# A change to a kernel

A Trainium2 kernel in raw Bass. Each change is traced through the code before it is run; then its result is given, and at the end why.

## The inputs

From the reference program:

~~~python
D_MODEL = 1024
BATCH = 1
SEQ = 512
DEPTH = 2
HEAD_DIM = 64
A_HEADS = 8
A_KV_HEADS = 2
B_HEADS = 8
B_KV_HEADS = 2
IDX_HEADS = 8
IDX_DIM = 64
WINDOW = 128
BLOCK = 128
TOPK_MAX = 256
ROPE_THETA = 10000.0
D_FF = ((-(-8 * D_MODEL // 3)) + 255) // 256 * 256
ALPHA = (2.0 * DEPTH) ** 0.25
BETA = (8.0 * DEPTH) ** -0.25
A_Q = A_HEADS * HEAD_DIM
A_KV = A_KV_HEADS * HEAD_DIM
B_Q = B_HEADS * HEAD_DIM
B_KV = B_KV_HEADS * HEAD_DIM
I_Q = IDX_HEADS * IDX_DIM
I_K = IDX_DIM
I_W = IDX_HEADS
_PIECES = [A_Q, A_KV, A_KV, B_Q, B_KV, B_KV, I_Q, I_K]
SPLITS = [int(v) for v in np.cumsum(_PIECES)]
D_IN = SPLITS[-1] + I_W
kernel_name = "hybrid_swa_sink_dsa_deepnorm_adaln"
_drawn_inputs = setup_inputs
def setup_inputs(seed: int = 0) -> dict:
    key = jax.random.key(seed)
    ks = jax.random.split(key, 20)
    f32 = jnp.float32
    nrm = lambda k, shape, s: jax.random.normal(k, shape, f32) * s
    x = nrm(ks[0], (BATCH, SEQ, D_MODEL), 1.0)
    c = nrm(ks[1], (BATCH, D_MODEL), 1.0)
    offset = jax.random.randint(ks[2], (BATCH, 1), 0, 1024, dtype=jnp.int32)
    positions = offset + jnp.arange(SEQ, dtype=jnp.int32)[None, :]
    w_ada = nrm(ks[3], (DEPTH, D_MODEL, 6 * D_MODEL), 0.5 * D_MODEL ** -0.5)
    b_ada = nrm(ks[4], (DEPTH, 6 * D_MODEL), 0.01)
    col_scale = np.ones((D_IN,), np.float32)
    col_scale[SPLITS[1]:SPLITS[2]] = BETA
    col_scale[SPLITS[4]:SPLITS[5]] = BETA
    w_in = nrm(ks[5], (DEPTH, D_MODEL, D_IN), D_MODEL ** -0.5) * jnp.asarray(col_scale)
    attn_sinks = nrm(ks[6], (DEPTH, A_HEADS), 1.0)
    g_a = 1.0 + nrm(ks[7], (DEPTH, A_Q), 0.02)
    g_b = 1.0 + nrm(ks[8], (DEPTH, B_Q), 0.02)
    w_o = nrm(ks[9], (DEPTH, A_Q + B_Q, D_MODEL), BETA * (A_Q + B_Q) ** -0.5)
    ln1_g = 1.0 + nrm(ks[10], (DEPTH, D_MODEL), 0.02)
    ln1_b = nrm(ks[11], (DEPTH, D_MODEL), 0.02)
    w_gate = nrm(ks[12], (DEPTH, D_MODEL, D_FF), D_MODEL ** -0.5)
    w_up = nrm(ks[13], (DEPTH, D_MODEL, D_FF), D_MODEL ** -0.5)
    w_down = nrm(ks[14], (DEPTH, D_FF, D_MODEL), BETA * D_FF ** -0.5)
    ln2_g = 1.0 + nrm(ks[15], (DEPTH, D_MODEL), 0.02)
    ln2_b = nrm(ks[16], (DEPTH, D_MODEL), 0.02)
    return {"x": x, "c": c, "positions": positions, "w_ada": w_ada, "b_ada": b_ada,
            "w_in": w_in, "attn_sinks": attn_sinks, "g_a": g_a, "g_b": g_b, "w_o": w_o,
            "ln1_g": ln1_g, "ln1_b": ln1_b, "w_gate": w_gate, "w_up": w_up, "w_down": w_down,
            "ln2_g": ln2_g, "ln2_b": ln2_b}
def setup_inputs(seed=0):
    import zlib
    import numpy as np
    out = dict(_drawn_inputs(seed))
    spreads = {}
    factors = {'attn_sinks': 4.013, 'g_a': 6.032, 'g_b': 5.72}
    for name, (base, spread) in spreads.items():
        noise = np.random.default_rng([zlib.crc32(name.encode()), seed]).standard_normal(out[name].shape)
        drawn = base * np.exp(spread * noise) if base else spread * noise
        out[name] = __import__('jax').numpy.asarray(drawn.astype(out[name].dtype))
    for name, factor in factors.items():
        out[name] = (out[name] * factor).astype(out[name].dtype)
    return out
~~~

## The kernel

This version passes the check below. Parts that the changes do not touch are left out, as marked.

~~~python
from contextlib import ExitStack
import numpy as np
import concourse.bass as bass
from concourse import mybir
F32 = mybir.dt.float32
F32R = mybir.dt.float32r
I32 = mybir.dt.int32
ALU = mybir.AluOpType
ACT = mybir.ActivationFunctionType
P = 128
D_MODEL, SEQ, DEPTH = 1024, 512, 2
HD = 64
HEADS = 8
KV_HEADS = 2
PAIRS = HEADS // KV_HEADS
TOPK = min(256, SEQ // 4)
D_FF = ((-(-8 * D_MODEL // 3)) + 255) // 256 * 256
ALPHA = (2.0 * DEPTH) ** 0.25
LN_EPS, RMS_EPS = 1e-5, 1e-6
ROPE_THETA = 10000.0
T = SEQ // P
KD = D_MODEL // P
HALF = D_MODEL // 2
FC = D_FF // P
FG = (12, FC - 12)
PW = 1024
CW = (512, 328, 512, 256, 512)
CK = (2, 2, 2, 4, 2)
CP = tuple(KD // k for k in CK)
C0P = tuple(sum(CP[:c]) for c in range(5))
WO_P = sum(CP)
GU_P = (WO_P + 8, WO_P + 8 + 2 * FG[0] + FG[0])
DN_P = (GU_P[0] + 2 * FG[0], GU_P[1] + 2 * FG[1])
NP = DN_P[1] + FG[1]
RING = 4
assert NP % RING == 0 and NP == 92 and D_MODEL == 1024 and SEQ == 512
PHASES = [(C0P[c], CP[c]) for c in range(5)] + [(WO_P, 4), (WO_P + 4, 4)]
# ... lines 38 to 56 stand in the diff
NEG = -1.0e38
def keys_of(unit):
    kind, t = unit
    lo = max(t - 1, 0) * P if kind == "A" else 0
    return lo, (t + 1) * P
def build_trunk(nc, x, c_col, positions, inv_freq, weights, w_ada, b_ada, ln_col, ln_row, sinks, g_col, out):
    with ExitStack() as ctx:
        def sb(name, shape, dt=F32, on=ctx):
            return on.enter_context(nc.sbuf_tensor(name, shape, dt))
        def sem(name):
            return ctx.enter_context(nc.semaphore(name))
        bank = [ctx.enter_context(nc.psum_tensor(f"bank{i}", [P, 512], F32)) for i in range(8)]
        w_raw = sb("w_raw", [P, RING, PW])
        w_hi = sb("w_hi", [P, RING, PW], F32R)
        w_lo = sb("w_lo", [P, RING, PW], F32R)
        xs = sb("xs", [P, T, D_MODEL])
        hT_hi = sb("hT_hi", [P, KD, SEQ], F32R)
        hT_lo = sb("hT_lo", [P, KD, SEQ], F32R)
        scratch = sb("scratch", [P, PW])
# ... lines 76 to 82 left out
        band = sb("band", [P, 2 * P])
# ... lines 84 to 90 left out
        gcol = sb("gcol", [P, DEPTH, 2, 4])
        nsink = sb("nsink", [P, DEPTH, HEADS])
        stats = sb("stats", [P, T, 2, 6])
        mean_var = sb("mean_var", [P, T, 2])
# ... lines 95 to 100 stand in the diff
        recip = sb("recip", [P, 2, HEADS])
        top8 = sb("top8", [P, T, 8])
# ... lines 103 to 110 stand in the diff
            pT = sb("pT", [P, PT_RING, 512], on=att)
            y = sb("y", [P, 2, 512], on=att)
        rel = pq[:, 0]
        prob = pq[:, 1]
# ... lines 115 to 132 left out
        hi_ready = sem("hi_ready")
        lo_ready = sem("lo_ready")
        piece_used = sem("piece_used")
        tile_done = sem("tile_done")
        x_transposed = sem("x_transposed")
        coef_ready = sem("coef_ready")
        h_scaled_dve = sem("h_scaled_dve")
        h_scaled_act = sem("h_scaled_act")
# ... lines 141 to 146 stand in the diff
        idx_scored = sem("idx_scored")
        relu_done = sem("relu_done")
        idx_acc = sem("idx_acc")
# ... lines 150 to 157 left out
        av_done = sem("av_done")
        rs_asked = sem("rs_asked")
# ... lines 160 to 166 stand in the diff
        xhat_ready = sem("xhat_ready")
        affine_done = sem("affine_done")
# ... lines 169 to 180 left out
        rope_table = sem("rope_table")
        def converted(l, p):
# ... lines 183 to 188 stand in the diff
            if t < T - 1:
                eng.wait_ge(tile_done, l * 33 + 3 * q + t + 1)
            else:
                eng.wait_ge(piece_used, used(l, PHASES[q][0] + PHASES[q][1] - 1))
# ... lines 193 to 198 left out
        def at_chunk(l, c, t):
            return 20 * l + 4 * c + t + 1
        def at_head(l, u, h):
            return 64 * l + 8 * u + h + 1
        def at_unit(l, u):
            return 8 * l + u + 1
        def at_z(l, q, t):
            return 24 * l + 4 * (q - WO0) + t + 1
        def rs_index(l, r):
            return 16 * l + r
# ... lines 209 to 301 left out
        def _(pe):
            nc.tensor.sem_inc(piece_used, RING)
            def wait_piece(l, p):
                pe.wait_ge(hi_ready, converted(l, p))
                pe.wait_ge(lo_ready, converted(l, p))
            def split_product(dst, a_hi, a_lo, b_hi, b_lo, first, last):
                pe.matmul(dst, a_hi, b_hi, start=first, stop=False)
                pe.matmul(dst, a_hi, b_lo, start=False, stop=False)
                return pe.matmul(dst, a_lo, b_hi, start=False, stop=last)
# ... lines 311 to 374 left out
            def project_first(l):
                p0, n = PHASES[0]
                for pair in range(2):
                    for j in range(n):
# ... lines 379 to 381 left out
                        for t in (2 * pair, 2 * pair + 1):
# ... lines 383 to 386 left out
                            rows = slice(t * P, (t + 1) * P)
                            for kk in range(CK[0]):
                                k = j * CK[0] + kk
                                cols = slice(kk * CW[0], (kk + 1) * CW[0])
                                m = split_product(bank[BANKS[0] + t][:], hT_hi[:, k, rows], hT_lo[:, k, rows],
                                                  w_hi[:, s, cols], w_lo[:, s, cols], k == 0, k == KD - 1)
                            if t == T - 1:
                                m.then_inc(piece_used, 1)
                            elif j == n - 1:
                                m.then_inc(tile_done, 1)
                        if pair == 0 and j == 1:
                            transpose_x(2 * l, T - 1, 4)
            def project(l, c, j0, j1):
                def wait_tile(t):
                    if c == 1:
                        pe.wait_ge(h_scaled_dve, scaled_dve(2 * l, T - 1))
                        pe.wait_ge(h_scaled_act, at_tile(2 * l, T - 1))
# ... lines 404 to 410 stand in the diff
                elif c == 2:
# ... lines 412 to 421 stand in the diff
                m.then_inc(qk_transposed, 1)
            def index_scores(l):
                for i, t in enumerate(IDX_TILES):
                    for h in range(HEADS):
                        n = 24 * l + 8 * i + h
                        if i == 0 and h < 4:
                            pe.wait_ge(qk_ready, at_chunk(l, 1, T - 1))
# ... lines 429 to 431 left out
                        pe.matmul(bank[4 + h % 4][:, 0:(t + 1) * P], qT[g:g + HD, 0, h // 2, t * P:(t + 1) * P],
                                  kT[g:g + HD, 0, 0:(t + 1) * P], start=True, stop=True).then_inc(idx_scored, 1)
            def head_scores(l, u, h):
                kind, t = UNITS[u]
                lo, hi = keys_of(UNITS[u])
# ... lines 437 to 450 stand in the diff
                pe.wait_ge(probs, at_head(l, u, h))
                if before := back(u, h, 2):
                    wait_pT(pe, l, *before)
                n = 8 * u + h
                for b in range((hi - lo) // P):
# ... lines 456 to 458 left out
            def head_values(l, u, h):
                kind, t = UNITS[u]
                lo, hi = keys_of(UNITS[u])
                wait_pT(pe, l, u, h)
                if h == 0:
# ... lines 464 to 498 stand in the diff
                def wait_turn(j, i):
                    pe.wait_ge(hi_ready, i * 4 + converted(l, GU_P[g] + j))
                    pe.wait_ge(lo_ready, i * 4 + converted(l, GU_P[g] + j))
                    pe.wait_ge(gate_read if j % 2 == 0 else gu_ready, i * 2 + (gu_before(l, g) + j // 2 + 1))
                def product(j, cols):
# ... lines 504 to 573 left out
            for l in range(DEPTH):
# ... lines 575 to 582 left out
                project(l, 2, 2, 4)
                project(l, 3, 0, 2)
                for t in range(T):
# ... lines 586 to 592 stand in the diff
                    wait_pT(pe, l, 7, 6)
# ... lines 594 to 596 left out
                def wait_wo0(t):
                    pe.wait_ge(yT_lo, at_unit(l, 7))
# ... lines 599 to 613 left out
                for t in range(T):
                    finish_tile(l, WO1, t, hT_hi, hT_lo, wait_wo1)
                    if t == 0:
                        pe.wait_ge(z_done, at_z(l, WO0, T - 1))
# ... lines 618 to 626 left out
        def _(act):
            conv = [0]
            def convert(l, upto):
                while conv[0] < min(l * NP + upto, DEPTH * NP):
# ... lines 631 to 637 stand in the diff
                act.wait_ge(x_transposed, at_tile(stage, t))
# ... lines 639 to 641 left out
                if t == 0 and stage % 2 == 1:
                    act.wait_ge(yT_lo, at_unit(stage // 2, 7))
# ... lines 644 to 652 left out
                convert(stage // 2, upto)
                act.wait_ge(h_scaled_act, at_tile(stage, t))
                act.wait_ge(h_scaled_dve, scaled_dve(stage, t))
                nc.scalar.activation(hT_hi[:, :, t * P:(t + 1) * P],
# ... lines 657 to 663 stand in the diff
                    elif l > 0 and c == 0:
                        act.wait_ge(qk_transposed, at_chunk(l - 1, 4, t))
                    elif l > 0:
                        act.wait_ge(p_transposed, 64 * l)
                    nc.scalar.activation(pq[:, (c // 2) % 2, t, :], src[:], ACT.Copy).then_inc(proj_evac, 1)
                elif c == 1:
                    if l > 0:
                        act.wait_ge(qk_transposed, at_chunk(l - 1, 3, t))
                    for d in range(2):
# ... lines 673 to 684 stand in the diff
                    act.wait_ge(idx_scored, 24 * (l + 1))
                n = (4, 2, 4, 1, 4)[c]
                cols = slice(t * P, (t + 1) * P)
                if c in (1, 3):
                    dst = kT[:, 0:2, cols] if c == 1 else kT[:, 2:3, cols]
                else:
                    dst = qT[:, (c // 2) % 2, :, cols]
                nc.scalar.activation(dst, bank[qk_bank(c, t)][:, 0:n * P].rearrange("p (j s) -> p j s", j=n), ACT.Copy)\
                    .then_inc(qk_ready, 1)
            def relu(l, i, h):
                n = 24 * l + 8 * i + h
                act.wait_ge(idx_scored, n + 1)
                if 8 * i + h >= P_RING:
                    act.wait_ge(idx_acc, n - P_RING + 1)
# ... lines 699 to 703 left out
            def exponential(l, u, h):
                lo, hi = keys_of(UNITS[u])
# ... lines 706 to 708 left out
                nc.scalar.activation(p, p, ACT.Exp, scale=-1.0, bias=nmax[:, u % 2, h:h + 1],
                                     accum_out=rowsum[:, u % 2, h:h + 1]).then_inc(probs, 1)
            def copy_p(l, u, h):
                lo, hi = keys_of(UNITS[u])
                act.wait_ge(p_transposed, at_head(l, u, h))
                if before := back(u, h, PT_RING):
                    act.wait_ge(av_done, at_head(l, *before))
                nc.scalar.activation(pT[:, h % PT_RING, 0:hi - lo], bank[6 + h % 2][:, 0:hi - lo], ACT.Copy)\
                    .then_inc(pT_act, 1)
# ... lines 718 to 732 stand in the diff
                        if h == 7 and UNITS[u][0] == "A":
                            sink_weight(l, u)
                    if 0 <= i - LAG_T < 64:
# ... lines 736 to 749 stand in the diff
                s0 = slot(l, p0)
                with act.Fori(0, FG[g] // 2) as i:
                    for f in range(2):
                        act.wait_ge(piece_used, i * 4 + used(l, p0 + 2 * f))
                        nc.scalar.activation(silu_g[:, f, :], bank[GU_BANK[g] + 2 * f][:], ACT.Silu)\
                            .then_inc(gate_read, 1)
                        for j in (2 * f + 4, 2 * f + 5):
                            s = (s0 + j) % RING
                            act.wait_ge(raw_in[s], i * 16 + 16 * ((l * NP + p0 + j) // RING + 1))
                            act.wait_ge(piece_used, i * 4 + (l * NP + p0 + j + 1))
                            nc.scalar.activation(w_hi[:, s, :], w_raw[:, s, :], ACT.Copy).then_inc(hi_ready, 1)
# ... lines 761 to 777 left out
            for l in range(DEPTH):
# ... lines 779 to 794 left out
                for t in range(T):
                    evacuate(l, 3, t)
                convert(l, C0P[4] + 3)
                for t in range(T):
                    copy_qk(l, 2, t)
# ... lines 800 to 807 stand in the diff
                for t in range(2):
# ... lines 809 to 823 left out
        def _(dve):
# ... lines 825 to 827 left out
            def step(ins):
                steps[0] += 1
                ins.then_inc(dve_step, 1)
                dve.wait_ge(dve_step, steps[0])
            def convert(l, upto):
# ... lines 833 to 840 stand in the diff
                    n = g * KD + k
# ... lines 842 to 844 left out
            def ada_piece(n, k, g):
# ... lines 846 to 849 left out
                if k == 0:
                    if g >= 2:
                        dve.wait_ge(mod_reduced, g - 1)
                    nc.vector.tensor_scalar(ada_acc[:, g % 2, :], ada_w[:, n % RING, :], cc[:, 1, 0:1], None,
                                            ALU.mult).then_inc(ada_used, 1)
# ... lines 855 to 863 left out
            def h_coefficients(stage):
                l, second = stage // 2, stage % 2
                sh, sc = mod[:, 6 * l + 3 * second, :], mod[:, 6 * l + 3 * second + 1, :]
                nc.vector.scalar_tensor_tensor(out=hcoef[:, stage, 0, :], in0=sc, scalar=1.0,
                                               in1=lnc[:, stage, 0, :], op0=ALU.add, op1=ALU.mult)
                step(nc.vector.scalar_tensor_tensor(out=hcoef[:, stage, 1, :], in0=sc, scalar=1.0,
                                                    in1=lnc[:, stage, 1, :], op0=ALU.add, op1=ALU.mult))
                nc.vector.tensor_tensor(hcoef[:, stage, 1, :], hcoef[:, stage, 1, :], sh, ALU.add)\
                    .then_inc(coef_ready, 1)
                dve.wait_ge(coef_ready, stage + 1)
# ... lines 874 to 880 stand in the diff
                nc.vector.tensor_tensor(scratch[:].rearrange("p (k s) -> p k s", k=KD),
                                        ident[:].unsqueeze(1).to_broadcast([P, KD, P]),
                                        mod[:, g, :].unsqueeze(2).to_broadcast([P, KD, P]), ALU.mult)\
# ... lines 884 to 906 left out
            def rope(l, c, t):
# ... lines 908 to 921 left out
                nc.vector.tensor_tensor(v, a, b, ALU.add).then_inc(roped, 1)
            def add_index_head(l, i, h):
                t = IDX_TILES[i]
                w = (t + 1) * P
                n = 24 * l + 8 * i + h
# ... lines 927 to 937 stand in the diff
                    own = scores[:, SC_AT[t] + t * P:SC_AT[t] + w]
                    step(nc.vector.tensor_tensor(own, own, band[:, P:2 * P], ALU.add))
            def top_rounds(r0, r1):
                for r in range(r0, r1):
                    for t in IDX_TILES:
                        sc = scores[:, SC_AT[t]:SC_AT[t] + (t + 1) * P]
                        steps[0] += 1
                        if r > 0:
                            dve.wait_ge(dve_step, steps[0] - 3)
                        nc.vector.max(top8[:, t, :], sc).then_inc(dve_step, 1)
                    for t in IDX_TILES:
                        sc = scores[:, SC_AT[t]:SC_AT[t] + (t + 1) * P]
                        steps[0] += 1
                        dve.wait_ge(dve_step, steps[0] - 3)
                        nc.vector.match_replace(out=sc, in_to_replace=top8[:, t, :], in_values=sc, imm_value=TAKEN)\
# ... lines 953 to 960 stand in the diff
                n = 8 * u + h
                dve.wait_ge(scored, at_head(l, u, h))
                if n >= P_RING:
                    dve.wait_ge(p_transposed, at_head(l, u, h) - P_RING)
                else:
                    dve.wait_ge(qk_transposed, at_chunk(l, 2, T - 1))
                if h == 0 and u >= 2:
                    dve.wait_ge(probs, at_head(l, u - 2, 7))
                if kind == "A":
# ... lines 970 to 978 stand in the diff
                lo, hi = keys_of(UNITS[u])
                dve.wait_ge(p_transposed, at_head(l, u, h))
                if before := back(u, h, PT_RING):
                    dve.wait_ge(av_done, at_head(l, *before))
                nc.vector.tensor_copy(pT[:, h % PT_RING, 0:hi - lo], bank[6 + h % 2][:, 0:hi - lo]).then_inc(pT_dve, 1)
# ... lines 984 to 987 left out
            def norm_y(l, u):
                kind, t = UNITS[u]
# ... lines 990 to 992 left out
                if kind == "A":
                    dve.wait_ge(sink_exp, 4 * l + u + 1)
                    step(nc.vector.tensor_tensor(es[:, b, :], rowsum[:, b, :], es[:, b, :], ALU.add))
                    total = es[:, b, :]
                step(nc.vector.reciprocal(recip[:, b, :], total))
# ... lines 998 to 1037 stand in the diff
                cols = slice(half * HALF, (half + 1) * HALF)
                wait_phase(dve, l, q, t)
                nc.vector.tensor_tensor(ztmp[:], bank[BANKS[q] + t][:], gt_row[:, cols], ALU.mult)\
# ... lines 1041 to 1045 left out
                if q in (WO0, WO1, DN10, DN11):
                    steps[0] += 1
                    nc.vector.bn_stats(stats[:, t, half, :], xs[:, t, cols]).then_inc(dve_step, 1)
# ... lines 1049 to 1133 left out
            def rope_signs():
# ... lines 1135 to 1137 left out
                nc.vector.tensor_scalar(sin_t[:, :, 0:32], s, -1.0, None, ALU.mult)
                nc.vector.tensor_copy(sin_t[:, :, 32:64], s)
# ... lines 1140 to 1175 stand in the diff
                s0 = slot(l, p0)
                with_ada = (l, g) == (0, 0)
                def low_half(i, j):
                    s = (s0 + j) % RING
                    dve.wait_ge(hi_ready, i * 4 + converted(l, p0 + j))
                    nc.vector.tensor_tensor(w_lo[:, s, :], w_raw[:, s, :], w_hi[:, s, :].bitcast(F32),
                                            ALU.subtract).then_inc(lo_ready, 1)
# ... lines 1183 to 1235 left out
            for l in range(DEPTH):
# ... lines 1237 to 1252 left out
                convert(l, C0P[2] + 2)
                for t in range(T):
                    rope(l, 1, t)
                convert(l, C0P[2] + 3)
# ... lines 1257 to 1265 stand in the diff
                convert(l, C0P[4] + 1)
                for t in range(T):
                    rope(l, 2, t)
# ... lines 1269 to 1278 stand in the diff
                    take_mod(3, 4)
                gate_diagonal(l, 0)
# ... lines 1281 to 1345 left out
        cols = slice(half * HALF, (half + 1) * HALF)
# ... lines 1347 to 1377 left out
    rows = np.stack([np.stack([g, b]) for l in range(DEPTH)
                     for g, b in ((ln1_g[l], ln1_b[l]), (ln2_g[l], ln2_b[l]))])
    before = np.concatenate([np.stack([one, zero])[None], rows[:-1]])
# ... lines 1381 to 1403 left out
~~~

## The check

Each version is built for the chip and then run in the instruction-level simulator with its race detector on. The run must end, and the outputs must be finite and agree with the reference within bounds. A version can fail by a data race, a semaphore race, a deadlock, NaN or inf, wrong values, a read of memory that it has not written, or a refusal by the build. The simulator fills memory that was never written with NaN and refuses most reads of bytes that still belong to an earlier tile.

## Change 1, to the kernel above

~~~diff
--- before.py
+++ after.py
@@ -38,19 +38,25 @@
 for _g in range(2):
     PHASES += [(DN_P[_g], FG[_g] // 2), (DN_P[_g] + FG[_g] // 2, FG[_g] // 2)]
 WO0, WO1, DN00, DN01, DN10, DN11 = range(5, 11)
-BANKS = {0: 0, 1: 4, 2: 0, 3: 0, 4: 0, WO0: 0, WO1: 4, DN00: 0, DN01: 4, DN10: 4, DN11: 0}
+BANKS = {0: 0, 1: 4, 2: 0, 3: 0, WO0: 0, WO1: 4, DN00: 0, DN01: 4, DN10: 4, DN11: 0}
 GU_BANK = (4, 0)
-UNITS = [("A", t) for t in range(T)] + [("B", 0), ("B", 3), ("B", 2), ("B", 1)]
+UNITS = [("A", t) for t in range(T)] + [("B", 0), ("B", 1), ("B", 3), ("B", 2)]
 IDX_TILES = (3, 2, 1)
-SC_AT = (0, 128, 384, 768)
-SC_W = 1280
+SC_AT = (None, 0, 256, 640)
+SC_W = 1152
 P_RING = 4
-S_BANKS = (3, 4, 5)
+S_BANKS = (3, 4)
+QB_BANK = 5
 PT_RING = 4
 DVE_HEADS = (3, 7)
 LAG_T, LAG_V = 3, 5
-ROPE_AT, QB_AT = (1, 3, 5, 7), (5, 7, 9, 11)
-LAG_NORM, LAG_SCALE, LAG_Y, LAG_GAIN, LAG_HI, LAG_LO = 6, 7, 9, 10, 11, 12
+LAG_NORM, LAG_ROOT, LAG_SCALE, LAG_Y, LAG_SPLIT = 6, 7, 8, 9, 10
+QB_STEPS = tuple(1 + 7 * n // 3 for n in range(T * CP[4]))
+ROPE_AT = tuple(QB_STEPS[CP[4] * t + CP[4] - 1] + 2 for t in range(T))
+QB_AT = tuple(r + 3 for r in ROPE_AT)
+WO_AT = (42, 47, 52, 57)
+MASKS_AT = 40
+EARLY_ROUNDS = 5
 SH1, SC1, GT1, SH2, SC2, GT2 = range(6)
 TAKEN = -3.3e38
 CUT = -3.1e38
@@ -95,6 +101,7 @@
         rs_in = sb("rs_in", [P, 32])
         rs_out = sb("rs_out", [P, 32])
         minus_half = sb("minus_half", [P, 1])
+        mean_sq = sb("mean_sq", [P, 2, 1])
         rowsum = sb("rowsum", [P, 2, HEADS])
         nmax = sb("nmax", [P, 2, HEADS])
         es = sb("es", [P, 2, HEADS])
@@ -103,8 +110,9 @@
         with ExitStack() as att:
             pq = sb("pq", [P, 2, T, 512], on=att)
             pk = sb("pk", [P, T, 256], on=att)
-            v_b = sb("v_b", [P, T, P + HEADS], on=att)
-            v_a = sb("v_a", [P, T, P], on=att)
+            v_b = sb("v_b", [P, T, P + HD], on=att)
+            v_a = sb("v_a", [P, T, P + HD], on=att)
+            wi = sb("wi", [P, T, HEADS], on=att)
             qT = sb("qT", [P, 2, PAIRS, SEQ], on=att)
             kT = sb("kT", [P, 3, SEQ], on=att)
             scores = sb("scores", [P, SC_W], on=att)
@@ -141,6 +149,8 @@
         h_hi = sem("h_hi")
         h_lo = sem("h_lo")
         proj_evac = sem("proj_evac")
+        y_normed = sem("y_normed")
+        y_squared = sem("y_squared")
         roped = sem("roped")
         qk_transposed = sem("qk_transposed")
         qk_ready = sem("qk_ready")
@@ -160,7 +170,6 @@
         rs_done = sem("rs_done")
         y_ready = sem("y_ready")
         y_transposed = sem("y_transposed")
-        y_scaled = sem("y_scaled")
         yT_hi = sem("yT_hi")
         yT_lo = sem("yT_lo")
         z_done = sem("z_done")
@@ -183,6 +192,10 @@
             return l * NP + p + 1
         def used(l, p):
             return RING + l * NP + p + 1
+        def gained(p):
+            l, j = p // NP, (p % NP - WO_P) % 4
+            return [(slice(kk * 512, (kk + 1) * 512), gcol[:, l, j // 2, (2 * j + kk) % 4:(2 * j + kk) % 4 + 1])
+                    for kk in range(2)]
         def slot(l, p):
             return (l * NP + p) % RING
         def wait_phase(eng, l, q, t):
@@ -404,7 +417,16 @@
                     else:
                         pe.wait_ge(proj_evac, at_chunk(l, (None, None, 0, 2, 3)[c], t))
                 accumulate(l, c, j0, j1, hT_hi, hT_lo, CK[c], CW[c], wait_tile)
-            def transpose_qk(l, c, t):
+            def wait_bank2(l, before):
+                kind, n = before
+                if kind == "y":
+                    pe.wait_ge(yT_hi, at_unit(l, n))
+                    pe.wait_ge(yT_lo, at_unit(l, n))
+                elif kind == "qb":
+                    pe.wait_ge(qk_ready, at_chunk(l, 4, n))
+                else:
+                    pe.wait_ge(proj_evac, at_chunk(l, 3, T - 1))
+            def transpose_qk(l, c, t, before=None):
                 pe.wait_ge(roped, at_chunk(l, c, t))
                 if c == 0:
                     pe.wait_ge(proj_evac, at_chunk(l, 1, t))
@@ -412,10 +434,8 @@
                     pe.wait_ge(relu_done, 24 * (l + 1))
                 elif c < 4:
                     pe.wait_ge(qk_ready, at_chunk(l, c - 1, t))
-                elif t == 0:
-                    pe.wait_ge(proj_evac, at_chunk(l, 4, 2))
-                else:
-                    pe.wait_ge(qk_ready, at_chunk(l, 4, t - 1))
+                else:
+                    wait_bank2(l, before)
                 for j in range((4, 2, 4, 1, 4)[c]):
                     src = pk[:, t, j * P:(j + 1) * P] if c in (1, 3) else pq[:, (c // 2) % 2, t, j * P:(j + 1) * P]
                     m = pe.transpose(bank[qk_bank(c, t)][:, j * P:(j + 1) * P], src, ident[:])
@@ -437,14 +457,14 @@
                 n = 8 * u + h
                 if n < len(S_BANKS):
                     pe.wait_ge(qk_ready, at_chunk(l, 3, T - 1))
-                    pe.wait_ge(proj_evac, at_chunk(l, 4, T - 1))
+                    pe.wait_ge(proj_evac, at_chunk(l, 3, T - 1))
                 else:
                     pe.wait_ge(masked, at_head(l, u, h) - len(S_BANKS))
-                if (u, h) == (4, 0):
-                    pe.wait_ge(qk_ready, at_chunk(l, 4, T - 1))
+                if kind == "B" and h == 0:
+                    pe.wait_ge(qk_ready, at_chunk(l, 4, t))
                 g = 64 * (h % 2)
                 q, k = (1, 2) if kind == "A" else (0, 1)
-                pe.matmul(bank[S_BANKS[n % 3]][:, 0:hi - lo], qT[g:g + HD, q, h // 2, t * P:(t + 1) * P],
+                pe.matmul(bank[S_BANKS[n % len(S_BANKS)]][:, 0:hi - lo], qT[g:g + HD, q, h // 2, t * P:(t + 1) * P],
                           kT[g:g + HD, k, lo:hi], start=True, stop=True).then_inc(scored, 1)
             def transpose_p(l, u, h):
                 lo, hi = keys_of(UNITS[u])
@@ -464,35 +484,55 @@
                     if u >= 2:
                         pe.wait_ge(y_ready, at_unit(l, u - 2))
                     else:
-                        pe.wait_ge(proj_evac, at_chunk(l, 4, T - 1))
+                        pe.wait_ge(proj_evac, at_chunk(l, 3, T - 1))
                 v = v_a if kind == "A" else v_b
                 g = 64 * (h % 2)
                 nb = (hi - lo) // P
+                w = P if h < HEADS - 1 else HD
                 for b in range(nb):
-                    m = pe.matmul(bank[u % 2][:, h * HD:(h + 1) * HD], pT[:, h % PT_RING, b * P:(b + 1) * P],
-                                  v[:, lo // P + b, g:g + HD], start=b == 0, stop=b == nb - 1)
+                    m = pe.matmul(bank[u % 2][:, h * HD:h * HD + w], pT[:, h % PT_RING, b * P:(b + 1) * P],
+                                  v[:, lo // P + b, g:g + w], start=b == 0, stop=b == nb - 1)
                 m.then_inc(av_done, 1)
-            def transpose_y(l, u):
+            def transpose_y(l, u, before):
                 pe.wait_ge(y_ready, at_unit(l, u))
-                if u == 0:
-                    pe.wait_ge(qk_ready, at_chunk(l, 4, T - 1))
-                else:
-                    pe.wait_ge(y_scaled, at_unit(l, u - 1))
+                wait_bank2(l, before)
                 for j in range(4):
                     m = pe.transpose(bank[2][:, j * P:(j + 1) * P], y[:, u % 2, j * P:(j + 1) * P], ident[:])
                 m.then_inc(y_transposed, 1)
+            def project_qb(l, t, j):
+                p = PHASES[4][0] + j
+                if t == 0:
+                    wait_piece(l, p)
+                if j == 0 and t > 0:
+                    pe.wait_ge(proj_evac, at_chunk(l, 4, t - 1))
+                rows = slice(t * P, (t + 1) * P)
+                s = slot(l, p)
+                for kk in range(CK[4]):
+                    k = j * CK[4] + kk
+                    cols = slice(kk * CW[4], (kk + 1) * CW[4])
+                    m = split_product(bank[QB_BANK][:], hT_hi[:, k, rows], hT_lo[:, k, rows],
+                                      w_hi[:, s, cols], w_lo[:, s, cols], k == 0, k == KD - 1)
+                if t == T - 1:
+                    m.then_inc(piece_used, 1)
+                elif j == CP[4] - 1:
+                    m.then_inc(tile_done, 1)
             def attention(l):
+                in_bank2 = ("chunk", 3)
                 for i in range(64 + LAG_Y):
                     if i < 64:
                         head_scores(l, i // 8, i % 8)
                     if 0 <= i - LAG_T < 64:
                         transpose_p(l, (i - LAG_T) // 8, (i - LAG_T) % 8)
+                    if i in QB_STEPS:
+                        project_qb(l, QB_STEPS.index(i) // CP[4], QB_STEPS.index(i) % CP[4])
                     if 0 <= i - LAG_V < 64:
                         head_values(l, (i - LAG_V) // 8, (i - LAG_V) % 8)
                     if i in QB_AT:
-                        transpose_qk(l, 4, QB_AT.index(i))
+                        transpose_qk(l, 4, QB_AT.index(i), in_bank2)
+                        in_bank2 = ("qb", QB_AT.index(i))
                     if (i - LAG_Y) % 8 == 7 and i > LAG_Y:
-                        transpose_y(l, (i - LAG_Y) // 8)
+                        transpose_y(l, (i - LAG_Y) // 8, in_bank2)
+                        in_bank2 = ("y", (i - LAG_Y) // 8)
             def gate_up(l, g):
                 s0 = slot(l, GU_P[g])
                 b0 = GU_BANK[g]
@@ -586,7 +626,6 @@
                     transpose_qk(l, 2, t)
                 for t in range(T):
                     transpose_qk(l, 3, t)
-                project(l, 4, 0, 4)
                 attention(l)
                 if l == 0:
                     pe.wait_ge(masked, at_head(l, 7, 7))
@@ -631,7 +670,13 @@
                     p = conv[0]
                     act.wait_ge(raw_in[p % RING], 16 * (p // RING + 1))
                     act.wait_ge(piece_used, p + 1)
-                    nc.scalar.activation(w_hi[:, p % RING, :], w_raw[:, p % RING, :], ACT.Copy).then_inc(hi_ready, 1)
+                    if WO_P <= p % NP < WO_P + 8:
+                        for cols, gain in gained(p):
+                            m = nc.scalar.activation(w_hi[:, p % RING, cols], w_raw[:, p % RING, cols], ACT.Copy,
+                                                     scale=gain)
+                    else:
+                        m = nc.scalar.activation(w_hi[:, p % RING, :], w_raw[:, p % RING, :], ACT.Copy)
+                    m.then_inc(hi_ready, 1)
                     conv[0] += 1
             def build_h(stage, t, b0, upto):
                 act.wait_ge(coef_ready, stage + 1)
@@ -657,7 +702,7 @@
                                      scratch[:].rearrange("p (k s) -> p k s", k=KD), ACT.Copy).then_inc(h_hi, 1)
             def evacuate(l, c, t):
                 wait_phase(act, l, c, t)
-                src = bank[BANKS[c] + t]
+                src = bank[QB_BANK if c == 4 else BANKS[c] + t]
                 if c in (0, 2, 4):
                     if c == 4:
                         act.wait_ge(idx_acc, 24 * (l + 1))
@@ -673,12 +718,14 @@
                         nc.scalar.activation(pk[:, t, d * HD:(d + 1) * HD], src[:, 0:HD], ACT.Copy)
                     nc.scalar.activation(pk[:, t, P:2 * P], src[:, HD:HD + P], ACT.Copy)
                     nc.scalar.activation(v_b[:, t, 0:P], src[:, HD + P:HD + 2 * P], ACT.Copy)
-                    nc.scalar.activation(v_b[:, t, P:P + HEADS], src[:, HD + 2 * P:HD + 2 * P + HEADS], ACT.Copy,
+                    nc.scalar.activation(v_b[:, t, P:P + HD], src[:, HD + P:2 * HD + P], ACT.Copy)
+                    nc.scalar.activation(wi[:, t, :], src[:, HD + 2 * P:HD + 2 * P + HEADS], ACT.Copy,
                                          scale=HEADS ** -0.5 * HD ** -0.5).then_inc(proj_evac, 1)
                 else:
                     act.wait_ge(qk_transposed, at_chunk(l, 1, t))
                     nc.scalar.activation(pk[:, t, 0:P], src[:, 0:P], ACT.Copy)
-                    nc.scalar.activation(v_a[:, t, :], src[:, P:2 * P], ACT.Copy).then_inc(proj_evac, 1)
+                    nc.scalar.activation(v_a[:, t, 0:P], src[:, P:2 * P], ACT.Copy)
+                    nc.scalar.activation(v_a[:, t, P:P + HD], src[:, P:P + HD], ACT.Copy).then_inc(proj_evac, 1)
             def copy_qk(l, c, t):
                 act.wait_ge(qk_transposed, at_chunk(l, c, t))
                 if c == 4 and t == 0:
@@ -718,15 +765,24 @@
             def sink_weight(l, u):
                 act.wait_ge(sink_diff, 4 * l + u + 1)
                 nc.scalar.activation(es[:, u % 2, :], es[:, u % 2, :], ACT.Exp).then_inc(sink_exp, 1)
+            def square_y(l, u):
+                act.wait_ge(y_normed, at_unit(l, u))
+                nc.scalar.activation(bank[u % 2][:], y[:, u % 2, :], ACT.Square, scale=512 ** -0.5,
+                                     accum_out=mean_sq[:, u % 2, :]).then_inc(y_squared, 1)
+            def scale_y(l, u):
+                n = rs_index(l, u)
+                act.wait_ge(rs_done, n + 1)
+                act.wait_ge(y_squared, at_unit(l, u))
+                nc.scalar.activation(y[:, u % 2, :], y[:, u % 2, :], ACT.Copy, scale=rs_out[:, n:n + 1])\
+                    .then_inc(y_ready, 1)
             def split_y(l, u):
                 kind, t = UNITS[u]
-                act.wait_ge(y_scaled, at_unit(l, u))
+                act.wait_ge(y_transposed, at_unit(l, u))
                 k0 = 0 if kind == "A" else 4
                 nc.scalar.activation(hT_hi[:, k0:k0 + 4, t * P:(t + 1) * P],
-                                     scratch[:, (u % 2) * 512:(u % 2 + 1) * 512].rearrange("p (k s) -> p k s", k=4),
-                                     ACT.Copy).then_inc(yT_hi, 1)
+                                     bank[2][:].rearrange("p (k s) -> p k s", k=4), ACT.Copy).then_inc(yT_hi, 1)
             def attention(l):
-                for i in range(64 + LAG_HI):
+                for i in range(64 + LAG_SPLIT):
                     if i < 64:
                         exponential(l, i // 8, i % 8)
                         u, h = i // 8, i % 8
@@ -736,14 +792,15 @@
                         u, h = (i - LAG_T) // 8, (i - LAG_T) % 8
                         if not on_dve(u, h):
                             copy_p(l, u, h)
+                    if i - 1 in QB_STEPS[CP[4] - 1::CP[4]]:
+                        evacuate(l, 4, QB_STEPS.index(i - 1) // CP[4])
                     if i in QB_AT:
                         copy_qk(l, 4, QB_AT.index(i))
-                    if (i - LAG_HI) % 8 == 7 and i > LAG_HI:
-                        split_y(l, (i - LAG_HI) // 8)
-                    if i == 40:
-                        convert(l, WO_P + 2)
-                    if i == 56:
-                        convert(l, WO_P + 4)
+                    for lag, part in ((LAG_NORM, square_y), (LAG_SCALE, scale_y), (LAG_SPLIT, split_y)):
+                        if (i - lag) % 8 == 7 and i > lag:
+                            part(l, (i - lag) // 8)
+                    if i in WO_AT:
+                        convert(l, WO_P + WO_AT.index(i) + 1)
             def feed(l, g):
                 p0 = GU_P[g]
                 f0 = gu_before(l, g)
@@ -800,8 +857,6 @@
                 for t in range(T):
                     copy_qk(l, 3, t)
                 convert(l, C0P[4] + 4)
-                for t in range(T):
-                    evacuate(l, 4, t)
                 attention(l)
                 for t in range(T):
                     convert(l, WO_P + 4 + t + 1)
@@ -833,8 +888,16 @@
                 while conv[0] < min(l * NP + upto, DEPTH * NP):
                     p = conv[0]
                     dve.wait_ge(hi_ready, p + 1)
-                    nc.vector.tensor_tensor(w_lo[:, p % RING, :], w_raw[:, p % RING, :],
-                                            w_hi[:, p % RING, :].bitcast(F32), ALU.subtract).then_inc(lo_ready, 1)
+                    if WO_P <= p % NP < WO_P + 8:
+                        for cols, gain in gained(p):
+                            m = nc.vector.scalar_tensor_tensor(out=w_lo[:, p % RING, cols],
+                                                               in0=w_raw[:, p % RING, cols], scalar=gain,
+                                                               in1=w_hi[:, p % RING, cols].bitcast(F32),
+                                                               op0=ALU.mult, op1=ALU.subtract)
+                    else:
+                        m = nc.vector.tensor_tensor(w_lo[:, p % RING, :], w_raw[:, p % RING, :],
+                                                    w_hi[:, p % RING, :].bitcast(F32), ALU.subtract)
+                    m.then_inc(lo_ready, 1)
                     conv[0] += 1
             def ada_group(g, k0=0, k1=KD):
                 for k in range(k0, k1):
@@ -874,7 +937,7 @@
             def gate_diagonal(l, which):
                 g = 6 * l + (GT1, GT2)[which]
                 if which == 0:
-                    dve.wait_ge(yT_lo, at_unit(l, 7))
+                    dve.wait_ge(roped, at_chunk(l, 4, T - 1))
                 else:
                     dve.wait_ge(h_lo, at_tile(2 * l + 1, T - 1))
                 step(nc.vector.tensor_scalar(mod[:, g, :], mod[:, g, :], 1.0, None, ALU.add))
@@ -927,11 +990,11 @@
                 dve.wait_ge(relu_done, n + 1)
                 part = rel[:, (8 * i + h) % P_RING, 0:w]
                 sc = scores[:, SC_AT[t]:SC_AT[t] + w]
-                wi = v_b[:, t, P + h:P + h + 1]
+                weight = wi[:, t, h:h + 1]
                 if h == 0:
-                    nc.vector.tensor_scalar(sc, part, wi, None, ALU.mult).then_inc(idx_acc, 1)
-                else:
-                    nc.vector.scalar_tensor_tensor(out=sc, in0=part, scalar=wi, in1=sc, op0=ALU.mult, op1=ALU.add)\
+                    nc.vector.tensor_scalar(sc, part, weight, None, ALU.mult).then_inc(idx_acc, 1)
+                else:
+                    nc.vector.scalar_tensor_tensor(out=sc, in0=part, scalar=weight, in1=sc, op0=ALU.mult, op1=ALU.add)\
                         .then_inc(idx_acc, 1)
                 dve.wait_ge(idx_acc, n + 1)
                 if h == HEADS - 1:
@@ -953,8 +1016,7 @@
                             .then_inc(dve_step, 1)
             def top_masks():
                 dve.wait_ge(dve_step, steps[0])
-                nc.vector.tensor_copy(scores[:, 0:P], band[:, P:2 * P])
-                step(nc.vector.tensor_scalar(scores[:, P:SC_W], scores[:, P:SC_W], CUT, NEG, ALU.is_gt, ALU.mult))
+                step(nc.vector.tensor_scalar(scores[:], scores[:], CUT, NEG, ALU.is_gt, ALU.mult))
             def mask_scores(l, u, h):
                 kind, t = UNITS[u]
                 lo, hi = keys_of(UNITS[u])
@@ -970,9 +1032,9 @@
                     mask = band[:] if t > 0 else band[:, P:2 * P]
                     start = nsink[:, l, h:h + 1]
                 else:
-                    mask = scores[:, SC_AT[t]:SC_AT[t] + hi - lo]
+                    mask = scores[:, SC_AT[t]:SC_AT[t] + hi - lo] if t > 0 else band[:, P:2 * P]
                     start = 3.0e38
-                nc.vector.tensor_tensor_reduce(out=prob[:, n % P_RING, 0:hi - lo], in0=bank[S_BANKS[n % 3]][:, 0:hi - lo],
+                nc.vector.tensor_tensor_reduce(out=prob[:, n % P_RING, 0:hi - lo], in0=bank[S_BANKS[n % len(S_BANKS)]][:, 0:hi - lo],
                                                in1=mask, scale=-(HD ** -0.5), scalar=start, op0=ALU.add,
                                                op1=ALU.min, accum_out=nmax[:, u % 2, h:h + 1]).then_inc(masked, 1)
             def copy_p(l, u, h):
@@ -998,40 +1060,21 @@
                 dve.wait_ge(av_done, at_head(l, u, 7))
                 if u >= 2:
                     dve.wait_ge(y_transposed, at_unit(l, u - 2))
-                step(nc.vector.tensor_tensor(y[:, b, :].rearrange("p (h d) -> p h d", h=HEADS),
-                                             bank[b][:].rearrange("p (h d) -> p h d", h=HEADS),
-                                             recip[:, b, :].unsqueeze(2).to_broadcast([P, HEADS, HD]), ALU.mult))
-                if u >= 2:
-                    dve.wait_ge(yT_hi, at_unit(l, u - 2))
-                    dve.wait_ge(yT_lo, at_unit(l, u - 2))
-                else:
-                    dve.wait_ge(roped, at_chunk(l, 4, T - 1))
+                nc.vector.tensor_tensor(y[:, b, :].rearrange("p (h d) -> p h d", h=HEADS),
+                                        bank[b][:].rearrange("p (h d) -> p h d", h=HEADS),
+                                        recip[:, b, :].unsqueeze(2).to_broadcast([P, HEADS, HD]), ALU.mult)\
+                    .then_inc(y_normed, 1)
+            def ask_root(l, u):
                 n = rs_index(l, u)
-                step(nc.vector.tensor_tensor_reduce(out=scratch[:, b * 512:(b + 1) * 512], in0=y[:, b, :],
-                                                    in1=y[:, b, :], scale=1.0, scalar=0.0, op0=ALU.mult,
-                                                    op1=ALU.add, accum_out=mean_var[:, 0, 0:1]))
-                nc.vector.tensor_scalar(rs_in[:, n:n + 1], mean_var[:, 0, 0:1], 1.0 / 512, RMS_EPS, ALU.mult,
-                                        ALU.add).then_inc(rs_asked, 1)
-            def scale_y(l, u):
-                n = rs_index(l, u)
-                dve.wait_ge(rs_done, n + 1)
-                nc.vector.tensor_scalar(y[:, u % 2, :], y[:, u % 2, :], rs_out[:, n:n + 1], None, ALU.mult)\
-                    .then_inc(y_ready, 1)
-            def gain_y(l, u):
-                kind, _ = UNITS[u]
-                g = gcol[:, l, 0 if kind == "A" else 1, :]
-                dve.wait_ge(y_transposed, at_unit(l, u))
-                dst = scratch[:, (u % 2) * 512:(u % 2 + 1) * 512].rearrange("p (k s) -> p k s", k=4)
-                nc.vector.tensor_tensor(dst, bank[2][:].rearrange("p (k s) -> p k s", k=4),
-                                        g.unsqueeze(2).to_broadcast([P, 4, P]), ALU.mult).then_inc(y_scaled, 1)
+                dve.wait_ge(y_squared, at_unit(l, u))
+                nc.vector.tensor_scalar(rs_in[:, n:n + 1], mean_sq[:, u % 2, :], RMS_EPS, None, ALU.add)\
+                    .then_inc(rs_asked, 1)
             def split_y(l, u):
                 kind, t = UNITS[u]
                 k0 = 0 if kind == "A" else 4
                 dve.wait_ge(yT_hi, at_unit(l, u))
                 cols = slice(t * P, (t + 1) * P)
-                nc.vector.tensor_tensor(hT_lo[:, k0:k0 + 4, cols],
-                                        scratch[:, (u % 2) * 512:(u % 2 + 1) * 512]
-                                        .rearrange("p (k s) -> p k s", k=4),
+                nc.vector.tensor_tensor(hT_lo[:, k0:k0 + 4, cols], bank[2][:].rearrange("p (k s) -> p k s", k=4),
                                         hT_hi[:, k0:k0 + 4, cols].bitcast(F32), ALU.subtract).then_inc(yT_lo, 1)
             def residual(l, q, t, first):
                 half = (q - WO0) % 2
@@ -1140,36 +1183,30 @@
                 nc.vector.tensor_copy(cos_t[:, :, 0:32], c)
                 step(nc.vector.tensor_copy(cos_t[:, :, 32:64], c))
             def attention(l):
-                rounds = TOPK // 8
-                done = [9]
-                def rounds_to(n):
-                    top_rounds(done[0], n)
-                    done[0] = n
-                for i in range(64 + LAG_LO):
+                done = EARLY_ROUNDS
+                for i in range(64 + LAG_SPLIT):
                     if i < 64:
                         u, h = i // 8, i % 8
-                        if i == 32:
-                            rounds_to(rounds)
-                            top_masks()
                         mask_scores(l, u, h)
                         if h == 7 and UNITS[u][0] == "A":
                             sink_difference(l, u)
-                        if i % 4 == 3 and 8 <= i < 32:
-                            rounds_to(9 + (i - 3) // 4)
+                    if i < MASKS_AT:
+                        upto = EARLY_ROUNDS + (TOPK // 8 - EARLY_ROUNDS) * (i + 1) // MASKS_AT
+                        top_rounds(done, upto)
+                        done = upto
+                        if i == MASKS_AT - 1:
+                            top_masks()
                     if 0 <= i - LAG_T < 64:
                         u, h = (i - LAG_T) // 8, (i - LAG_T) % 8
                         if on_dve(u, h):
                             copy_p(l, u, h)
                     if i in ROPE_AT:
                         rope(l, 4, ROPE_AT.index(i))
-                    for lag, part in ((LAG_NORM, norm_y), (LAG_SCALE, scale_y), (LAG_GAIN, gain_y),
-                                      (LAG_LO, split_y)):
+                    for lag, part in ((LAG_NORM, norm_y), (LAG_ROOT, ask_root), (LAG_SPLIT, split_y)):
                         if (i - lag) % 8 == 7 and i > lag:
                             part(l, (i - lag) // 8)
-                    if i == 40:
-                        convert(l, WO_P + 2)
-                    if i == 56:
-                        convert(l, WO_P + 4)
+                    if i in WO_AT:
+                        convert(l, WO_P + WO_AT.index(i) + 1)
             def feed(l, g):
                 p0 = GU_P[g]
                 f0 = gu_before(l, g)
@@ -1257,9 +1294,9 @@
                 for i in range(len(IDX_TILES)):
                     for h in range(HEADS):
                         add_index_head(l, i, h)
+                convert(l, C0P[3])
                 if l == 0:
                     ada_group(3, 4, KD)
-                convert(l, C0P[3])
                 top_rounds(0, 1)
                 convert(l, C0P[3] + 1)
                 top_rounds(1, 2)
@@ -1269,10 +1306,9 @@
                 convert(l, C0P[4] + 2)
                 for t in range(T):
                     rope(l, 3, t)
-                convert(l, C0P[4] + 3)
-                top_rounds(2, 4)
+                top_rounds(2, 3)
                 convert(l, C0P[4] + 4)
-                top_rounds(4, 9)
+                top_rounds(3, EARLY_ROUNDS)
                 attention(l)
                 if l == 0:
                     take_mod(2, 7)
~~~

### Trace

1. The diff, in order.
   - Constants: `BANKS` loses 4, `UNITS` becomes A0-3, B0, B1, B3, B2. `SC_AT`/`SC_W` are repacked, `S_BANKS=(3, 4)`, `QB_BANK=5`, and there are new lags and step tables.
   - SBUF: `mean_sq` and `wi` are new; `v_a` and `v_b` become 192 wide.
   - Semaphores: `y_normed` and `y_squared` are added, `y_scaled` is removed. `gained(p)` is new.
   - PE: `wait_bank2` guards bank 2; `head_scores` alternates two banks; `head_values` is 128 wide; `project_qb` runs inside `attention`.
   - ACT: the wo pieces get the gain; chunk 4 is evacuated from bank 5; `square_y`, `scale_y` and `split_y` read or write banks 0-2 and `y`; the loop order changes.
   - DVE: gained `w_lo`, `gate_diagonal` wait, `wi` as index weight, `top_masks` without a copy, `norm_y`/`ask_root`/`split_y`, top-k rounds spread over 40 steps, and `ada_group(3, 4, KD)` after `convert(l, C0P[3])`.

2. Step tables. `CP[4]` is 4, so n runs 0..15 and `1 + 7 * n // 3` gives 1,3,5,8 / 10,12,15,17 / 19,22,24,26 / 29,31,33,36. `ROPE_AT` is 10,19,28,38. `QB_AT` is 13,22,31,41. ACT evacuates when i-1 is 8, 17, 26 or 36, so at 9, 18, 27, 37, each before its rope.

3. `SC_AT`: tile 1 takes 0..256, tile 2 takes 256..640, tile 3 takes 640..1152, exactly `SC_W`. Tile 0's `None` is never sliced, because `if t > 0 else band[:, P:2 * P]` selects the band. Unit 5 (B1) masks first at i=40, and `top_masks` runs at the end of i=39. Rounds: `5 + 11*(i+1)//40` reaches 16 at i=39, which is `TOPK // 8` for TOPK=128. Each `dve_step` wait of `steps[0] - 3` is at least as late as the same tile's previous step when other steps intervene.

4. `head_values`: head 0 writes columns 0..128 from `v[.., 0:128]`; head 1 writes 64..192 from `v[.., 64:192]`; head 7 writes 448..512. Does the extra half spoil a result? Head h+1 starts with `start=b == 0` over exactly those columns, and the Trainium skill (PSUM) says such a first matmul overwrites. Heads run in order on PE. Columns 128..192 are written for both v tensors in `evacuate`. This closes.

5. Score banks: for n ≥ 2, `at_head - 2` means head n-2 has been masked, the previous user of bank n%2. Bank 5 is taken by `project_qb` at step 1, after `head_scores` waited on `qk_ready` for chunk 3, tile 3. The later tiles wait on `proj_evac` for the tile before. `qk_bank` is left out.

6. hT reuse: `split_y` of units 0..3 overwrites rows of tiles 0..3, while `project_qb` still reads hT. The y transposes are at PE i=16,24,32,40 and tile reads end at 8,17,26,36. `y_transposed` therefore comes after the reads in PE order, and matmuls complete in order. `act.wait_ge(y_transposed, ...)` closes it.

7. Gain: piece j holds k=2j and 2j+1; `gcol[:, l, j // 2, (2j+kk) % 4]` gives branch and chunk. The low half forms w·g − w_hi, consistent with ACT's scaled copy. A `[P,1]` scale is legal on ScalarE and a `[P,1]` scalar on VectorE. The load of `gcol` is left out; the removed `gain_y` read it with no wait of its own, so DVE's ordering lies earlier.

8. y chain for unit 0: DVE `norm_y` at 13, ACT `square_y` at 13, DVE `ask_root` at 14, ACT `scale_y` at 15, PE `transpose_y` at 16, both `split_y` at 17. `head_values` of unit 2 waits for `y_ready`, which ACT raises only after `y_squared`, so the write of the square into bank 0 is finished. Scale 512^-0.5 squared gives 1/512, so `mean_sq` is the mean.

9. Bank 2 on PE, in program order: qb0 at 13, y0 at 16, qb1 at 22, y1 at 24, qb2 at 31, y2 at 32, y3 at 40, qb3 at 41. Can every wait be met?
   - qb0 waits on chunk 3's evacuation: met.
   - y0 waits for `qk_ready` of qb0, made by ACT at i=13: met.
   - qb1 waits for y0's splits, made by ACT and DVE at i=17: met.
   - y1 at 24 waits for ACT's copy at 22. qb2 at 31 waits for y1's splits at 25. y2 at 32 waits for ACT's copy at 31: met.
   - y3 at 40 waits for y2's splits at 33: met. It leaves `in_bank2 = ("y", 3)`.
   - qb3 at 41 runs `wait_bank2(l, ("y", 3))`, so `pe.wait_ge(yT_hi, at_unit(l, 3))`, value 4 in layer 0.

10. Who raises `yT_hi` to 4? ACT's `split_y(l, 3)`. Its condition `(i - 10) % 8 == 7` holds at i=41 with (41-10)//8 = 3, so it runs in the same iteration i=41. There ACT's body is ordered: `exponential`, `copy_p`, the evacuation test, then `if i in QB_AT: copy_qk(l, 4, QB_AT.index(i))`, and only after it the loop over `square_y`, `scale_y`, `split_y`.

11. `copy_qk(0, 4, 3)` begins with `act.wait_ge(qk_transposed, at_chunk(l, c, t))` = 20·0+16+3+1 = 20. `transpose_qk` increments once per call, and calls for chunks 0-3 and qb0..qb2 make 19. The twentieth is PE's `transpose_qk(l, 4, 3)`, which stands behind `yT_hi >= 4`. ACT raises only 3 (i=17, 25, 33) before its own wait. PE waits for ACT and ACT waits for PE. DVE's `split_y(3)` waits on `yT_hi` too and cannot help.

12. Could the index be off by one? PE's y3 satisfies i-9=31, so i=40, before qb3. Had qb3 stood at 40 it would precede `transpose_y` in the body; at 41 it follows. The three earlier qb steps have at least five steps since the last y transpose, so only the fourth meets the cycle.

13. Remaining places: `gate_diagonal` now waits on `roped`, and the y path no longer touches `scratch`. The wo converts at 42..57 come after the qb pieces are released at 29..36, but ACT never gets there. The moved `ada_group` depends on left-out DMA order.

14. Weighing: bank sharing and hT reuse are ordered by printed waits. The cycle at i=41 of layer 0 does not depend on timing: PE is held on `yT_hi >= 4`, ACT on `qk_transposed >= 20`, and each increment lies behind the other wait. The forecast is a deadlock in the first layer's attention.

Verdict before the run: it deadlocks (chance of passing: 3 in 100).

### Result

The version deadlocked.

~~~text
DeadlockException: Deadlock detected!
simulate(): machine quiescent with 14 timeline(s) still parked — deadlock:
  Core 0: ACT waits for PE, PE waits for ACT.
  The program has branches, so an instruction said to be still to come may never run.
  Core 0: ACT is stuck at I-6438 (Activation, kernel.py:739): qk_transposed (Sem137) is 19 and must be >= 20. PE I-1494 (Matmult, kernel.py:441) would add 1, but comes 4 instructions after I-1490, where PE is stuck; 20 more instructions would add to it.
  Core 0: PE is stuck at I-1490 (EventSemaphore, just before kernel.py:441): yT_hi (Sem155) is 3 and must be >= 4. ACT I-6440 (Activation, kernel.py:782) would add 1, but comes 1 instruction after I-6438, where 
~~~

## Trying a fix

Steps 10 and 11 name it: ACT's I-6438 is `copy_qk(0, 4, 3)` with `qk_transposed` at 19 of 20, and PE's I-1490 is `wait_bank2` with `yT_hi` at 3 of 4. ACT must issue `split_y` before `copy_qk`, matching PE's bank 2 order. The message is cut.

~~~diff
--- before.py
+++ after.py
@@ -795,9 +795,9 @@
                     if i - 1 in QB_STEPS[CP[4] - 1::CP[4]]:
                         evacuate(l, 4, QB_STEPS.index(i - 1) // CP[4])
-                    if i in QB_AT:
-                        copy_qk(l, 4, QB_AT.index(i))
                     for lag, part in ((LAG_NORM, square_y), (LAG_SCALE, scale_y), (LAG_SPLIT, split_y)):
                         if (i - lag) % 8 == 7 and i > lag:
                             part(l, (i - lag) // 8)
+                    if i in QB_AT:
+                        copy_qk(l, 4, QB_AT.index(i))
                     if i in WO_AT:
                         convert(l, WO_P + WO_AT.index(i) + 1)
~~~

At i=41 `split_y(l, 3)` needs only the transpose PE issued at 40; it raises `yT_hi`, DVE raises `yT_lo`, and PE proceeds. The order also changes at 13, where `square_y` needs `norm_y` of 13, and at 31, where `scale_y` needs `ask_root` of 30; neither needs the delayed copy. No count or space changes. The remaining risk is a fault after step 41, in the wo gain, the left-out lines or layer 1, so a pass is likely. Chance of passing: 86 in 100.

The patched version passed the check.

The pass confirms that the reordered ACT stream gets past layer 0's attention and through the rest of both layers; the patched version was not run on a chip. It cures the fault: no wait is dropped or added and every part of the change stays. The price is that `copy_qk` now stands behind `square_y` at i=13 and `scale_y` at i=31. "ACT must issue" overstates, since `ROPE_AT` plus 2 would also place qb3 before y3 on PE.

## Why change 1 failed

The rule comes from the code and the message: two engines deadlock when each one's increment lies behind its own wait for the other. The hang guide of the Trainium skill names unsatisfiable semaphore waits as a cause of hangs, so a chip would hang too (not run). Before the change the order was safe: the last qb transpose stood at i=11 and the first y transpose at i=16, so the two uses of bank 2 never interleaved.

The trace in hindsight. The verdict was right. Steps 9 to 11 decided it.

Two side remarks are inexact. Step 12 counts three earlier qb steps with at least five steps since the last y transpose, but the qb transpose at 13 has no earlier y transpose in its layer and waits on chunk 3; the gaps for 22 and 31 are 6 and 7. Step 4 says that head h+1 starts "over exactly those columns", but that first matmul covers the extra half and, except for head 7, 64 further columns. Both conclusions stand.

The pass of the patched version settles the doubts in steps 5, 7 and 13 on `qk_bank`, the load of `gcol` and the moved `ada_group`, as far as the check reaches. Those rested on left-out lines. The trace named no second fault, and none showed.

To carry over. When several engines run the same software-pipelined loop and two producers share a PSUM bank, list for every step where both fall in the same or adjacent iterations the order of waits and increments on each engine. Where both consumers run on one engine, the consumer that frees the bank must stand before the consumer that waits for the bank's next contents.
